# A change to a kernel

A Trainium2 kernel in Tile. Each change is traced through the code before it is run; then its result is given, and at the end why.

## The inputs

From the reference program:

~~~python
D_MODEL = 1024
BATCH = 1
SEQ = 1024
DEPTH = 1
HEAD_DIM = 64
RET_HEADS = 8
ATTN_HEADS = 8
ATTN_KV_HEADS = 2
ATTN_GROUP = ATTN_HEADS // ATTN_KV_HEADS
RET_WIDTH = RET_HEADS * HEAD_DIM
ATTN_WIDTH = ATTN_HEADS * HEAD_DIM
KV_WIDTH = ATTN_KV_HEADS * HEAD_DIM
MIX_WIDTH = RET_WIDTH + ATTN_WIDTH
IN_PROJ_WIDTH = 4 * RET_WIDTH + ATTN_WIDTH + 2 * KV_WIDTH
CHUNK = 128
WINDOW = 128
BLOCK = 128
PLE_DIM = 256
FFN_HIDDEN = ((8 * D_MODEL + 767) // 768) * 256
ALPHA = (2.0 * DEPTH) ** 0.25
BETA = (8.0 * DEPTH) ** -0.25
LN_EPS = 1e-5
GN_EPS = 1e-5
NEG_INF = -1e30
kernel_name = "hybrid_retention_swa_deepnorm_encoder"
_drawn_inputs = setup_inputs
def setup_inputs(seed: int = 0) -> dict:
    key = jax.random.key(seed)
    ks = jax.random.split(key, 18)
    nrm = lambda k, shape, scale: jax.random.normal(k, shape, jnp.float32) * scale
    base_log2 = -5.0 - jnp.arange(RET_HEADS, dtype=jnp.float32)
    return {
        "x": nrm(ks[0], (BATCH, SEQ, D_MODEL), 1.0),
        "p": nrm(ks[1], (DEPTH, BATCH, SEQ, PLE_DIM), 1.0),
        "w_in": nrm(ks[2], (DEPTH, D_MODEL, IN_PROJ_WIDTH), D_MODEL ** -0.5),
        "ret_decay_fwd": base_log2[None] + nrm(ks[3], (DEPTH, RET_HEADS), 0.1),
        "ret_decay_bwd": base_log2[None] + nrm(ks[4], (DEPTH, RET_HEADS), 0.1),
        "ret_gn_gain": 1.0 + nrm(ks[5], (DEPTH, RET_WIDTH), 0.02),
        "attn_sink": nrm(ks[6], (DEPTH, ATTN_HEADS), 0.5),
        "w_out": nrm(ks[7], (DEPTH, MIX_WIDTH, D_MODEL), BETA * MIX_WIDTH ** -0.5),
        "ln1_gain": 1.0 + nrm(ks[8], (DEPTH, D_MODEL), 0.02),
        "ln1_bias": nrm(ks[9], (DEPTH, D_MODEL), 0.02),
        "w_ffn_gate": nrm(ks[10], (DEPTH, D_MODEL, FFN_HIDDEN), D_MODEL ** -0.5),
        "w_ffn_up": nrm(ks[11], (DEPTH, D_MODEL, FFN_HIDDEN), D_MODEL ** -0.5),
        "w_ffn_down": nrm(ks[12], (DEPTH, FFN_HIDDEN, D_MODEL), BETA * FFN_HIDDEN ** -0.5),
        "w_ple_proj": nrm(ks[13], (DEPTH, PLE_DIM, D_MODEL), BETA * PLE_DIM ** -0.5),
        "w_ple_gate": nrm(ks[14], (DEPTH, D_MODEL, D_MODEL), D_MODEL ** -0.5),
        "ln2_gain": 1.0 + nrm(ks[15], (DEPTH, D_MODEL), 0.02),
        "ln2_bias": nrm(ks[16], (DEPTH, D_MODEL), 0.02),
    }
def setup_inputs(seed=0):
    import zlib
    import numpy as np
    out = dict(_drawn_inputs(seed))
    spreads = {}
    factors = {'ret_gn_gain': 8.0,
     'attn_sink': 8.0,
     'ln1_gain': 2.96,
     'ln1_bias': 2.809,
     'ln2_gain': 2.864,
     'ln2_bias': 2.858}
    for name, (base, spread) in spreads.items():
        noise = np.random.default_rng([zlib.crc32(name.encode()), seed]).standard_normal(out[name].shape)
        drawn = base * np.exp(spread * noise) if base else spread * noise
        out[name] = __import__('jax').numpy.asarray(drawn.astype(out[name].dtype))
    for name, factor in factors.items():
        out[name] = (out[name] * factor).astype(out[name].dtype)
    return out
~~~

## The kernel

This version passes the check below.

~~~python
import concourse.bass as bass
import concourse.tile as tile
from concourse import mybir
F32 = mybir.dt.float32
F32R = mybir.dt.float32r
AF = mybir.ActivationFunctionType
ALU = mybir.AluOpType
AX = mybir.AxisListType
PSUM = bass.MemoryType.PSUM
P = 128
S = 1024
D = 1024
KT = D // P
NT = S // P
HF = 512
NPAIR = 4
HID = 2816
NHID = HID // P
ALPHA = 2.0 ** 0.25
EPS = 1e-5
NKT = 3 * P
C_ID, C_DP, C_DN, C_MF, C_MB, C_BD = 0, 128, 256, 384, 512, 640
C_QF, C_QB, C_BASE = 768, 896, 1024
C_KF, C_KB, C_MH, C_TWO = 1408, 1409, 1410, 1411
C_W = 1412
def layer(tc, xT, xn, w_first, w_mt, w_rv, w_out, w_pg, w_pe, pT, w_gu, w_dn,
          consts, dec_b, dec_c, sink, gng, lnp, out):
    nc = tc.nc
    act, dve, pool, pe, sp = nc.scalar, nc.vector, nc.gpsimd, nc.tensor, nc.sync
    import contextlib
    es = contextlib.ExitStack()
    ent = es.enter_context
    cp = ent(tc.tile_pool(name="cp", bufs=1))
    big = ent(tc.tile_pool(name="big", bufs=1))
    wp = ent(tc.tile_pool(name="wp", bufs=4))
    ps = ent(tc.tile_pool(name="ps", bufs=2, space=PSUM))
    uid = [0]
    def nm(s):
        uid[0] += 1
        return f"{s}{uid[0]}"
    def bank(tag, shape=(P, HF)):
        return ps.tile(list(shape), F32, tag=tag, bufs=NB[tag], name=nm("b" + tag))
    NB = {"mm": 2, "s": 2, "t": 2, "o": 2}
    ring = [t for k in range(4) for t in NB if k < NB[t]]
    rot = [0]
    def anybank(shape=(P, HF)):
        rot[0] += 1
        return bank(ring[rot[0] % 8], shape)
    def split(raw, hi, lo):
        act.activation(hi, raw, AF.Copy)
        dve.tensor_tensor(lo, raw, hi.bitcast(F32), ALU.subtract)
    def mm3(o, lh, ll, rh, rl, start, stop):
        pe.matmul(o, lh, rh, start=start, stop=False)
        pe.matmul(o, lh, rl, start=False, stop=False)
        pe.matmul(o, ll, rh, start=False, stop=stop)
    last = {}
    def cmm(key, *args, **kw):
        ins = pe.matmul(*args, **kw)
        if key in last:
            tc.add_manual_dep(ins.ins, last[key], mybir.DependencyInfo(
                mybir.DependencyClass.NoSync, mybir.DependencyReason.DATA), reason="accumulation order")
        last[key] = ins.ins.name
    def rawt(w):
        return wp.tile([P, w], F32, tag="raw", bufs=2, name=nm("raw"))
    def unit(src, pl=None, tag="w", cut=1):
        r = rawt(HF)
        sp.dma_start(r, src)
        t = (pl or wp).tile([P, 2, HF], F32R, tag=tag, bufs=4, name=nm("w"))
        split(r, t[:, 0, :], t[:, 1, :])
        return t
    def unit2(src, pl=None, tag="w"):
        r = rawt(2 * HF)
        sp.dma_start(r, src)
        ts = []
        for i in range(2):
            t = (pl or wp).tile([P, 2, HF], F32R, tag=tag, bufs=4, name=nm("w"))
            split(r[:, i * HF:(i + 1) * HF], t[:, 0, :], t[:, 1, :])
            ts.append(t)
        return ts
    def big8(tag):
        return big.tile([P, 2, S], F32R, tag=tag, bufs=4, name=nm("H"))
    bp = es.enter_context(contextlib.ExitStack())
    bpool = bp.enter_context(tc.tile_pool(name="bp", bufs=1))
    def bt(shape, tag, bufs=None, dt=F32):
        return bpool.tile(list(shape), dt, tag=tag, bufs=bufs, name=nm(tag))
    xr4 = bt([P, 4, S], "rv")
    xraw = [xr4[:, k, :] for k in range(4)] + [bt([P, S], t) for t in ("kdec", "pt", "qq", "av")]
    xs = []
    st = {}
    for (m, h), t in zip([(m, h) for m in range(4) for h in range(2)], [t for t in ("mm", "t", "s", "o") for _ in range(NB[t])]):
        st[m, h] = bank(t)
    wf = []
    for kt in range(KT):
        r = xraw[kt]
        xt = big8(f"H{kt // 4}")
        if kt == 0:
            w0 = rawt(2 * HF)
            sp.dma_start(w0[:, :HF], w_first[0][:, :HF])
            for h in range(2):
                sl = slice(h * HF, (h + 1) * HF)
                sp.dma_start(r[:, sl], xT[kt][:, sl])
            sp.dma_start(w0[:, HF:], w_first[0][:, HF:])
            wf = []
            for j in range(2):
                wt_ = wp.tile([P, 2, HF], F32R, tag="w", bufs=4, name=nm("w"))
                wr = w0[:, j * HF:(j + 1) * HF]
                dve.tensor_copy(wt_[:, 0, :], wr)
                dve.tensor_tensor(wt_[:, 1, :], wr, wt_[:, 0, :].bitcast(F32), ALU.subtract)
                wf.append(wt_)
        else:
            if kt % 2 == 0:
                wf = unit2(w_first[kt // 2])
            sp.dma_start(r, xT[kt])
        w = wf[kt % 2]
        for h in range(2):
            sl = slice(h * HF, (h + 1) * HF)
            split(r[:, sl], xt[:, 0, sl], xt[:, 1, sl])
        xs.append(xt)
        for m, h in ([(m, h) for m in range(4) for h in range(2)] if kt else [(m, h) for h in range(2) for m in range(4)]):
            sl = slice(h * HF, (h + 1) * HF)
            mm3(st[m, h], w[:, 0, m * P:(m + 1) * P], w[:, 1, m * P:(m + 1) * P],
                xt[:, 0, sl], xt[:, 1, sl], kt == 0, kt == KT - 1)
    cst = cp.tile([P, C_W], F32, name="cst")
    sp.dma_start(cst, consts)
    ident = cst[:, C_ID:C_ID + P]
    skb = cp.tile([P, 8], F32, name="skb")
    sp.dma_start(skb, sink.partition_broadcast(P))
    gn = cp.tile([P, 4], F32, name="gn")
    sp.dma_start(gn, gng)
    rr = cp.tile([P, 24], F32, name="rr")
    sp.dma_start(rr[:, 0:16], dec_b.partition_broadcast(P))
    for h in range(2):
        sp.dma_start(rr[64 * h:64 * h + 64, 16:24], dec_c[h].partition_broadcast(64))
    lt = cp.tile([P, 4, 24], F32, name="lt")
    t_, u_, d_, m_ = (lt[:, i, :] for i in range(4))
    pool.tensor_tensor(t_, cst[:, C_TWO:C_TWO + 1].to_broadcast([P, 24]), rr, ALU.pow)
    dve.tensor_scalar(u_, t_, -1.0, 1.0, ALU.mult, ALU.add)
    act.activation(rr, u_, AF.Ln)
    dve.tensor_scalar(d_, u_, 1.0, None, ALU.subtract)
    dve.tensor_scalar(m_, d_, 0.0, None, ALU.is_equal)
    dve.tensor_tensor(d_, d_, m_, ALU.subtract)
    dve.tensor_tensor(rr, rr, m_, ALU.subtract)
    dve.reciprocal(m_, d_)
    dve.tensor_tensor(rr, rr, m_, ALU.mult)
    lg = cp.tile([P, 24], F32, name="lg")
    dve.scalar_tensor_tensor(lg, rr, -1.0, t_, ALU.mult, ALU.mult)
    kd = cp.tile([P, 2, 8], F32, name="kd")
    act.activation(kd[:, 0, :], lg[:, 0:8], AF.Exp, scale=cst[:, C_KF:C_KF + 1])
    act.activation(kd[:, 1, :], lg[:, 8:16], AF.Exp, scale=cst[:, C_KB:C_KB + 1])
    cd = cp.tile([P, 8], F32, name="cd")
    act.activation(cd, lg[:, 16:24], AF.Exp, scale=float(P))
    def slope(i, g):
        return 2.0 ** -(i + 4 * g + 1)
    def ev_rk(b, rk, h):
        act.activation(rk[:, h * HF:(h + 1) * HF], b, AF.Copy, scale=0.125)
    def ev_rq(b, rq, h):
        dve.tensor_copy(rq[:, h * HF:(h + 1) * HF], b)
    def ev_aq(b, qs, h, i):
        sl = slice(h * HF, (h + 1) * HF)
        for g in range(2):
            sc_ = 0.125 / slope(i, g)
            a = slice(64 * g, 64 * g + 64)
            z = slice(64 * (1 - g), 64 * (1 - g) + 64)
            act.activation(qs[g][a, sl], b[a], AF.Copy, scale=sc_)
            dve.scalar_tensor_tensor(qs[g][z, sl], b[a], sc_, qs[g][a, sl].bitcast(F32), ALU.mult, ALU.subtract)
    def new_pair():
        return (bt([P, S], "rkq", 3), bt([P, S], "rkq", 3),
                [bt([P, S], "aq", 3, F32R) for _ in range(2)])
    pairs = [new_pair()]
    k1 = [bt([P, S], f"k1{g}", dt=F32R) for g in range(2)]
    klo = bt([P, S], "klo", dt=F32R)
    for h in range(2):
        ev_rk(st[0, h], pairs[0][0], h)
        ev_rq(st[1, h], pairs[0][1], h)
    for h in range(2):
        sl = slice(h * HF, (h + 1) * HF)
        b = st[2, h]
        for g in range(2):
            a = slice(64 * g, 64 * g + 64)
            z = slice(64 * (1 - g), 64 * (1 - g) + 64)
            act.activation(k1[g][a, sl], b[a], AF.Copy)
            dve.tensor_tensor(klo[a, sl], b[a], k1[g][a, sl].bitcast(F32), ALU.subtract)
            act.activation(k1[g][z, sl], b[a], AF.Copy)
    for h in range(2):
        ev_aq(st[3, h], pairs[0][2], h, 0)
    def mtile(idx, evac):
        w = unit2(w_mt[idx])
        for h in range(2):
            sl = slice(h * HF, (h + 1) * HF)
            b = bank("mm")
            for kt in range(KT):
                c = slice((kt % 4) * P, (kt % 4 + 1) * P)
                wk = w[kt // 4]
                mm3(b, wk[:, 0, c], wk[:, 1, c], xs[kt][:, 0, sl], xs[kt][:, 1, sl], kt == 0, kt == KT - 1)
            evac(b, h)
    av = bt([P, NT, P], "av")
    def ev_av(b, h):
        tmp = bt([P, HF], "ym", 2)
        dve.tensor_copy(tmp, b)
        tb = bank("t", (P, 4, P))
        for j in range(4):
            pe.transpose(tb[:, j, :], tmp[:, j * P:(j + 1) * P], ident)
        act.activation(av[:, 4 * h:4 * h + 4, :], tb, AF.Copy)
    rv = bt([P, NT, HF], "rv")
    def proj_rv():
        wr = []
        for kt in range(KT):
            r = rawt(HF)
            sp.dma_start(r, w_rv[kt])
            t = big.tile([P, 2, HF], F32R, tag="A", bufs=8, name=nm("A")) if kt < 6 else \
                bt([P, 2, HF], ("pt", "qq")[kt - 6], dt=F32R)
            split(r, t[:, 0, :], t[:, 1, :])
            wr.append(t)
        for t in range(NT):
            b = bank("mm")
            c = slice(t * P, (t + 1) * P)
            for kt in range(KT):
                mm3(b, xs[kt][:, 0, c], xs[kt][:, 1, c], wr[kt][:, 0, :], wr[kt][:, 1, :], kt == 0, kt == KT - 1)
            if t % 2:
                dve.tensor_copy(rv[:, t, :], b)
            else:
                act.activation(rv[:, t, :], b, AF.Copy)
    def retention_tables(i):
        qd = bt([P, 2, P], "qd")
        for d, c in ((0, C_QF), (1, C_QB)):
            act.activation(qd[:, d, :], cst[:, c:c + P], AF.Exp, scale=lg[:, 16 + 4 * d + i:17 + 4 * d + i])
        dt = bt([P, 2, P], "dt")
        for h in range(2):
            e = bt([P, 2, P], "sc", 3)
            act.activation(e[:, 0, :], cst[:, C_DP:C_DP + P], AF.Exp, scale=lg[:, 2 * i + h:2 * i + h + 1])
            act.activation(e[:, 1, :], cst[:, C_DN:C_DN + P], AF.Exp, scale=lg[:, 8 + 2 * i + h:9 + 2 * i + h])
            pool.tensor_tensor(e, e, cst[:, C_MF:C_MF + 2 * P].rearrange("p (a b) -> p a b", a=2), ALU.mult)
            pool.tensor_tensor(dt[:, h, :], e[:, 0, :], e[:, 1, :], ALU.add)
        return qd, dt
    def retention(i, y):
        rk, rq, _ = pairs[i]
        qd, dt = retention_tables(i)
        A = [bt([P, NT - 1, P], f"kv{d}") for d in range(2)]
        for hh in range(2):
            tb = bank("t", (P, 4, P))
            for j in range(4):
                n = 4 * hh + j
                pe.transpose(tb[:, j, :], rk[:, n * P:(n + 1) * P], ident)
            kdec = bt([P, 2, 4, P], "kdec")
            for d in range(2):
                dve.tensor_tensor(
                    kdec[:, d].rearrange("p n (h e) -> p n h e", h=2),
                    tb.rearrange("p n (h e) -> p n h e", h=2),
                    kd[:, d, 2 * i:2 * i + 2].unsqueeze(1).unsqueeze(3).to_broadcast([P, 4, 2, 64]),
                    ALU.mult)
            for d in range(2):
                b = bank("t", (P, 4, P))
                js = [j for j in range(4) if 4 * hh + j != (7, 0)[d]]
                for j in js:
                    n = 4 * hh + j
                    pe.matmul(b[:, j, :], kdec[:, d, j, :], rv[:, n, i * P:(i + 1) * P], start=True, stop=True)
                j0, j1 = js[0], js[-1] + 1
                dve.tensor_tensor(A[d][:, 4 * hh + j0 - d:4 * hh + j1 - d, :], b[:, j0:j1, :],
                                  cst[:, C_BD:C_BD + P].unsqueeze(1).to_broadcast([P, j1 - j0, P]), ALU.mult)
        for n in range(1, 7):
            dve.scalar_tensor_tensor(A[0][:, n, :], A[0][:, n - 1, :], cd[:, i:i + 1], A[0][:, n, :], ALU.mult, ALU.add)
            k = 6 - n
            dve.scalar_tensor_tensor(A[1][:, k, :], A[1][:, k + 1, :], cd[:, 4 + i:5 + i], A[1][:, k, :], ALU.mult, ALU.add)
        yms = []
        for hh in range(2):
            sl = slice(hh * HF, (hh + 1) * HF)
            pt = bt([P, 2, 4, P], "pt")
            for h in range(2):
                b = bank("s", (P, 4, P))
                for j in range(4):
                    c = slice((4 * hh + j) * P, (4 * hh + j + 1) * P)
                    pe.matmul(b[:, j, :], rk[64 * h:64 * h + 64, c], rq[64 * h:64 * h + 64, c], start=True, stop=True)
                dve.tensor_tensor(pt[:, h], b, dt[:, h, :].unsqueeze(1).to_broadcast([P, 4, P]), ALU.mult)
            qq = bt([P, 2, 4, P], "qq")
            for d in range(2):
                dve.tensor_tensor(qq[:, d], rq[:, sl].rearrange("p (n c) -> p n c", n=4),
                                  qd[:, d, :].unsqueeze(1).to_broadcast([P, 4, P]), ALU.mult)
            o = bank("o", (P, 4, P))
            for j in range(4):
                n = 4 * hh + j
                cr = [(qq[:, d, j, :], A[d][:, (n - 1, n)[d], :]) for d in range(2) if n != (0, 7)[d]]
                def inner(h, start, stop):
                    e = slice(64 * h, 64 * h + 64)
                    cmm(("r", i, hh), o[:, j, e], pt[:, h, j, :], rv[:, n, i * P + 64 * h:i * P + 64 * h + 64],
                              start=start, stop=stop)
                if len(cr) == 2:
                    cmm(("r", i, hh), o[:, j, :], *cr[0], start=True, stop=False)
                    inner(0, False, False)
                    inner(1, False, False)
                    cmm(("r", i, hh), o[:, j, :], *cr[1], start=False, stop=True)
                else:
                    for h in range(2):
                        e = slice(64 * h, 64 * h + 64)
                        cmm(("r", i, hh), o[:, j, e], cr[0][0], cr[0][1][:, e], start=True, stop=False)
                        inner(h, False, True)
            og = o.rearrange("p n (h e) -> p (n h) e", h=2)
            sm = bt([P, 3, 8], "sm", 2)
            dve.tensor_reduce(sm[:, 0, :], og, AX.X, ALU.add, negate=True)
            ym = bt([P, 8, 64], "ym", 2)
            dve.scalar_tensor_tensor(ym, sm[:, 0, :].unsqueeze(2).to_broadcast([P, 8, 64]), 1.0 / 64, og, ALU.mult, ALU.add)
            sq = bt([P, 8, 64], "sq", 2)
            act.activation(sq, ym, AF.Square)
            dve.tensor_reduce(sm[:, 1, :], sq, AX.X, ALU.add)
            dve.tensor_scalar(sm[:, 1, :], sm[:, 1, :], 1.0 / 64, EPS, ALU.mult, ALU.add)
            pool.tensor_tensor(sm[:, 2, :], sm[:, 1, :], cst[:, C_MH:C_MH + 1].to_broadcast([P, 8]), ALU.pow)
            dve.tensor_tensor(ym, ym, sm[:, 2, :].unsqueeze(2).to_broadcast([P, 8, 64]), ALU.mult)
            yms.append(ym.rearrange("p (n h) e -> p n (h e)", h=2))
        def tail():
            for hh in range(2):
                tb = bank("t", (P, 4, P))
                for j in range(4):
                    pe.transpose(tb[:, j, :], yms[hh][:, j, :], ident)
                act.activation(y[:, hh * HF:(hh + 1) * HF].rearrange("p (n c) -> p n c", n=4), tb, AF.Copy,
                               scale=gn[:, i:i + 1])
        return tail
    def attention(i, y):
        qs = pairs[i][2]
        sts, os = {}, {}
        def block(n):
            hh, j = divmod(n, 4)
            if j == 0:
                sts[hh] = bt([P, 4, 4, 2], "st", 2)
            st_ = sts[hh]
            lo, hi = max(n - 1, 0), min(n + 2, NT)
            nk = (hi - lo) * P
            tc0 = C_BASE + (lo - n + 1) * P
            qc = slice(n * P, (n + 1) * P)
            sc = [bt([P, NKT + 4], "sc", 3) for _ in range(2)]
            for g in range(2):
                pool.tensor_copy(sc[g][:, nk:nk + 1], skb[:, 2 * i + g:2 * i + g + 1])
            for g in range(2):
                a = slice(64 * g, 64 * g + 64)
                b = bank("s")
                pe.matmul(b[:, :nk], qs[g][:, qc], k1[g][:, lo * P:hi * P], start=True, stop=False)
                pe.matmul(b[:, :nk], qs[g][a, qc], klo[a, lo * P:hi * P], start=False, stop=True)
                dve.tensor_tensor_reduce(sc[g][:, :nk], cst[:, tc0:tc0 + nk], b[:, :nk], slope(i, g),
                                         skb[:, 2 * i + g:2 * i + g + 1], ALU.add, ALU.max, st_[:, 0, j, g:g + 1])
            dve.tensor_scalar(st_[:, 1, j, :], st_[:, 0, j, :], -1.0, None, ALU.mult)
            for g in range(2):
                act.activation(sc[g][:, :nk + 1], sc[g][:, :nk + 1], AF.Exp, bias=st_[:, 1, j, g:g + 1],
                               accum_out=st_[:, 2, j, g:g + 1])
            pts = []
            for g in range(2):
                tb = bank("t", (P, 4, P))
                for kb in range(hi - lo):
                    pe.transpose(tb[:, kb, :], sc[g][:, kb * P:(kb + 1) * P], ident)
                p_ = bt([P, 3, P], "ptr", 4)
                act.activation(p_[:, :hi - lo, :], tb[:, :hi - lo, :], AF.Copy)
                pts.append(p_)
            return lo, hi, pts
        def pv(n, lo, hi, pts):
            hh, j = divmod(n, 4)
            if j == 0:
                os[hh] = bank("o", (P, 4, P))
            for kb in range(hi - lo):
                for g in range(2):
                    cmm(("a", i, hh), os[hh][64 * g:64 * g + 64, j, :], av[:, lo + kb, 64 * g:64 * g + 64],
                        pts[g][:, kb, :], start=kb == 0, stop=kb == hi - lo - 1)
        def finish(hh):
            yv = y[:, hh * HF:(hh + 1) * HF].rearrange("p (n c) -> p n c", n=4)
            act.activation(yv, os[hh], AF.Copy)
            st_ = sts[hh]
            dve.reciprocal(st_[:, 3], st_[:, 2])
            rb = bt([P, 4, 2, 64], "sq", 2)
            pool.tensor_copy(rb, st_[:, 3].unsqueeze(3).to_broadcast([P, 4, 2, 64]))
            tb = bank("t", (P, 4, P))
            for j in range(4):
                pe.transpose(tb[:, j, :], rb[:, j].rearrange("p g e -> p (g e)"), ident)
            dve.tensor_tensor(yv, yv, tb, ALU.mult)
        held = None
        for n in range(NT):
            got = block(n)
            if held is not None:
                pv(n - 1, *held)
                if n == 5:
                    finish(0)
            held = got
        def tail():
            pv(NT - 1, *held)
            finish(1)
        return tail
    ys = [None] * 8
    def ytile(k):
        ys[k] = big.tile([P, S], F32, tag="A", bufs=8, name=nm("y"))
        return ys[k]
    def project(i):
        pr = new_pair()
        pairs.append(pr)
        mtile(3 * i - 2, lambda b, h: ev_rk(b, pr[0], h))
        mtile(3 * i - 1, lambda b, h: ev_rq(b, pr[1], h))
        mtile(3 * i, lambda b, h: ev_aq(b, pr[2], h, i))
    def ev_rg(i):
        def f(b, h):
            s = bt([P, HF], "sq", 2)
            sl = slice(h * HF, (h + 1) * HF)
            act.activation(s, b, AF.Silu)
            dve.tensor_tensor(ys[2 * i][:, sl], ys[2 * i][:, sl], s, ALU.mult)
        return f
    def gate(i):
        mtile(10 + i, ev_rg(i))
    mtile(0, ev_av)
    ta = attention(0, ytile(1))
    proj_rv()
    ta()
    tr = retention(0, ytile(0))
    project(1)
    tr()
    for i in range(1, NPAIR):
        tr = retention(i, ytile(2 * i))
        ta = attention(i, ytile(2 * i + 1))
        if i < 3:
            project(i + 1)
            ta()
            tr()
            gate(i - 1)
        else:
            gate(2)
            ta()
            tr()
            gate(3)
    bp.close()
    cpool = ent(tc.tile_pool(name="cpool", bufs=1, reuse_waits="tile"))
    def ct(shape, tag, bufs=None, dt=F32):
        return cpool.tile(list(shape), dt, tag=tag, bufs=bufs, name=nm(tag))
    order = [0, 1, 2, 3, 4, 5, 7, 6]
    yT = []
    for n, k in enumerate(order):
        t = big8(f"H{n // 4}")
        split(ys[k], t[:, 0, :], t[:, 1, :])
        yT.append(t)
    def load_ln(k):
        r = []
        for j in range(2):
            g = ct([P, D], "ln", 2)
            sp.dma_start(g, lnp[2 * k + j].partition_broadcast(P))
            r.append(g)
        return r
    accs, stts = [], []
    def load_x(t):
        if t == 2:
            xr = [ct([P, HF], "sg", 2) for _ in range(2)]
        else:
            r = rawt(D)
            xr = [r[:, h * HF:(h + 1) * HF] for h in range(2)]
        for h in range(2):
            sp.dma_start(xr[h], xn[t, h])
        return xr
    def zpart(t, h, b, xr):
        dve.scalar_tensor_tensor(accs[t][:, h * HF:(h + 1) * HF], xr[h], ALPHA, b, ALU.mult, ALU.add)
        ln_stats(t, h)
    def ln_stats(t, h):
        dve.bn_stats(stts[t][:, 6 * h:6 * h + 6], accs[t][:, h * HF:(h + 1) * HF])
    def ln_rstd(t):
        stt = stts[t]
        dve.bn_aggr(stt[:, 12:14], stt[:, 0:12])
        dve.tensor_scalar(stt[:, 14:15], stt[:, 13:14], EPS, None, ALU.add)
        pool.tensor_tensor(stt[:, 15:16], stt[:, 14:15], cst[:, C_MH:C_MH + 1], ALU.pow)
    def ln1_apply(t):
        stt = stts[t]
        ln_rstd(t)
        dve.scalar_tensor_tensor(accs[t], accs[t], stt[:, 12:13], ln1[0], ALU.subtract, ALU.mult)
        dve.scalar_tensor_tensor(accs[t], accs[t], stt[:, 15:16], ln1[1], ALU.mult, ALU.add)
    hT = [None, None]
    def to_hT(t):
        hh = hT[t // 4]
        tt = slice((t % 4) * P, (t % 4 + 1) * P)
        for q in range(2):
            tb = anybank((P, 4, P))
            for j in range(4):
                k = 4 * q + j
                pe.transpose(tb[:, j, :], accs[t][:, k * P:(k + 1) * P], ident)
            act.activation(hh[:, 0, 4 * q:4 * q + 4, tt], tb, AF.Copy)
            dve.tensor_tensor(hh[:, 1, 4 * q:4 * q + 4, tt], tb, hh[:, 0, 4 * q:4 * q + 4, tt].bitcast(F32), ALU.subtract)
        act.activation(accs[t], accs[t], AF.Copy, scale=ALPHA)
    wo = []
    for kt in range(4):
        wo.append(unit2(w_out[kt], *((wp, "w") if kt < 2 else (cpool, "u"))))
    wbig = ct([P, 4, 2, 2, HF], "h1", dt=F32R)
    for kt in range(4):
        r = rawt(2 * HF)
        sp.dma_start(r, w_out[4 + kt])
        for j in range(2):
            split(r[:, j * HF:(j + 1) * HF], wbig[:, kt, j, 0, :], wbig[:, kt, j, 1, :])
        wo.append([wbig[:, kt, j] for j in range(2)])
    def outp(b, t, h, kt):
        c = slice(t * P, (t + 1) * P)
        w = wo[kt][h]
        mm3(b, yT[kt][:, 0, c], yT[kt][:, 1, c], w[:, 0, :], w[:, 1, :], kt == 0, kt == KT - 1)
    def new_acc():
        accs.append(big.tile([P, D], F32, tag="A", bufs=8, name=nm("acc")))
        stts.append(ct([P, 16], "stt", 8))
    bs = {(t, h): bank(ring[2 * t + h]) for t in range(4) for h in range(2)}
    for kt in range(KT):
        for t in range(4):
            for h in range(2):
                outp(bs[t, h], t, h, kt)
    ln1 = load_ln(0)
    for t in range(4):
        new_acc()
        xr = load_x(t)
        for h in range(2):
            zpart(t, h, bs[t, h], xr)
    hT[0] = ct([P, 2, KT, HF], "h0", dt=F32R)
    for t in range(4, NT):
        new_acc()
        bb = [anybank() for _ in range(2)]
        for kt in range(KT):
            for h in range(2):
                outp(bb[h], t, h, kt)
        ln1_apply(t - 4)
        to_hT(t - 4)
        xr = load_x(t)
        for h in range(2):
            zpart(t, h, bb[h], xr)
    for t in range(4, NT):
        ln1_apply(t)
    hT[1] = ct([P, 2, KT, HF], "h1", dt=F32R)
    for t in range(4, NT):
        to_hT(t)
    def ple(h):
        sl = slice(h * HF, (h + 1) * HF)
        wpg = []
        for k in range(4):
            wpg += unit2(w_pg[h, k], *((wp, "w") if k % 2 == 0 else (cpool, "u")))
        wpe = big8("H1")
        r = ct([P, D], "ln", 2)
        sp.dma_start(r, w_pe[h])
        split(r, wpe[:, 0, :], wpe[:, 1, :])
        for t in range(NT):
            r = ct([P, 2 * P], "pr", 2)
            sp.dma_start(r, pT[t])
            pt = ct([P, 2, 2 * P], "p", 1, F32R)
            split(r, pt[:, 0, :], pt[:, 1, :])
            hh = hT[t // 4]
            tt = slice((t % 4) * P, (t % 4 + 1) * P)
            b2 = anybank()
            for k in range(2):
                c = slice(k * P, (k + 1) * P)
                mm3(b2, pt[:, 0, c], pt[:, 1, c], wpe[:, 0, k * HF:(k + 1) * HF], wpe[:, 1, k * HF:(k + 1) * HF], k == 0, k == 1)
            b = anybank()
            for kt in range(KT):
                w = wpg[kt]
                mm3(b, hh[:, 0, kt, tt], hh[:, 1, kt, tt], w[:, 0, :], w[:, 1, :], kt == 0, kt == KT - 1)
            sg = ct([P, HF], "sg", 2)
            act.activation(sg, b, AF.Sigmoid)
            dve.tensor_tensor(sg, sg, b2, ALU.mult)
            dve.tensor_tensor(accs[t][:, sl], accs[t][:, sl], sg, ALU.add)
    groups = [list(range(2 * g, 2 * g + 2)) for g in range(9)] + [list(range(18, 22))]
    def gate_up(j):
        wg = unit2(w_gu[j, 0])
        wu = unit2(w_gu[j, 1], cpool, "u")
        at = big8("H0")
        for h in range(2):
            sl = slice(h * HF, (h + 1) * HF)
            bb = []
            for w in (wg, wu):
                b = anybank()
                for kt in range(KT):
                    c = slice((kt % 4) * P, (kt % 4 + 1) * P)
                    wk = w[kt // 4]
                    mm3(b, wk[:, 0, c], wk[:, 1, c], hT[h][:, 0, kt, :], hT[h][:, 1, kt, :], kt == 0, kt == KT - 1)
                bb.append(b)
            sg = ct([P, HF], "sg", 2)
            act.activation(sg, bb[0], AF.Silu)
            dve.tensor_tensor(sg, sg, bb[1], ALU.mult)
            split(sg, at[:, 0, sl], at[:, 1, sl])
        return at
    def down_w(j):
        r = ct([P, D], "ln", 2)
        sp.dma_start(r, w_dn[j])
        t = big8("H1")
        split(r, t[:, 0, :], t[:, 1, :])
        return t
    def down(ats, wds, last):
        n = len(ats)
        for t in range(NT):
            c = slice(t * P, (t + 1) * P)
            for h in range(2):
                sl = slice(h * HF, (h + 1) * HF)
                b = anybank()
                for k in range(n):
                    mm3(b, ats[k][:, 0, c], ats[k][:, 1, c], wds[k][:, 0, sl], wds[k][:, 1, sl], k == 0, k == n - 1)
                dve.tensor_tensor(accs[t][:, sl], accs[t][:, sl], b, ALU.add)
                if last:
                    ln_stats(t, h)
            if last and t:
                ln2_apply(t - 1)
        if last:
            ln2_apply(NT - 1)
    def ln2_apply(t):
        ln_rstd(t)
        stt = stts[t]
        if t == NT - 1:
            for h in range(2):
                sl = slice(h * HF, (h + 1) * HF)
                a = accs[t][:, sl]
                dve.scalar_tensor_tensor(a, a, stt[:, 12:13], ln2[0][:, sl], ALU.subtract, ALU.mult)
                dve.scalar_tensor_tensor(a, a, stt[:, 15:16], ln2[1][:, sl], ALU.mult, ALU.add)
                sp.dma_start(out[t][:, sl], a)
        else:
            dve.scalar_tensor_tensor(stt[:, 14:15], stt[:, 12:13], -1.0, stt[:, 15:16], ALU.mult, ALU.mult)
            a = accs[t]
            act.activation(a, a, AF.Identity, bias=stt[:, 14:15], scale=stt[:, 15:16])
            dve.tensor_tensor(a, a, ln2[0], ALU.mult)
            pool.tensor_tensor(a, a, ln2[1], ALU.add)
            sp.dma_start(out[t], a)
    prev = None
    for g, grp in enumerate(groups):
        ats = [gate_up(j) for j in grp]
        if prev is not None:
            down(*prev, False)
        prev = (ats, [down_w(j) for j in grp])
        if g == 0:
            ple(0)
        elif g == 1:
            ple(1)
    ln2 = load_ln(1)
    down(*prev, True)
    es.close()
def const_table():
    import numpy as np
    c = np.zeros((P, C_W), np.float32)
    s = np.arange(P, dtype=np.float32)[:, None]
    k = np.arange(P, dtype=np.float32)[None, :]
    c[:, C_ID:C_ID + P] = np.eye(P)
    c[:, C_DP:C_DP + P] = np.maximum(k - s, 0)
    c[:, C_DN:C_DN + P] = np.maximum(s - k, 0)
    c[:, C_MF:C_MF + P] = k >= s
    c[:, C_MB:C_MB + P] = k <= s
    c[:, C_BD:C_BD + P] = (k // 64) == (s // 64)
    c[:, C_QF:C_QF + P] = k + 1
    c[:, C_QB:C_QB + P] = P - k
    d = np.abs(np.arange(NKT, dtype=np.float32)[None, :] - P - s)
    c[:, C_BASE:C_BASE + NKT] = np.where(d <= P, -d, np.float32(-1e33))
    c[:, C_KF] = P - 1 - s[:, 0]
    c[:, C_KB] = s[:, 0]
    c[:, C_MH] = -0.5
    c[:, C_TWO] = 2.0
    return c
def kernel(**inputs):
    import numpy as np
    import concourse.bacc as bacc
    from concourse.bass_utils import run_bass_kernel_spmd
    a = {k: np.asarray(v) for k, v in inputs.items()}
    w = a["w_in"][0]
    RQ, RK, RV, RG, AQ, AK, AV = 0, 512, 1024, 1536, 2048, 2560, 2688
    def cols(c, n=P):
        return w[:, c:c + n]
    def aqt(i):
        return np.concatenate([cols(AQ + 64 * i, 64), cols(AQ + 64 * (4 + i), 64)], axis=1)
    def mt(m):
        return m.reshape(KT, P, P).transpose(1, 0, 2).reshape(P, KT * P)
    x = a["x"][0]
    wo = a["w_out"][0]
    rows = []
    for i in range(4):
        rows.append(wo[i * P:(i + 1) * P])
        rows.append(np.concatenate([wo[512 + 64 * i:576 + 64 * i], wo[768 + 64 * i:832 + 64 * i]], axis=0))
    mts = [mt(cols(AV))]
    for i in range(1, 4):
        mts += [mt(cols(RK + i * P)), mt(cols(RQ + i * P)), mt(aqt(i))]
    mts += [mt(cols(RG + i * P)) for i in range(4)]
    wg, wu = a["w_ffn_gate"][0], a["w_ffn_up"][0]
    df, db = a["ret_decay_fwd"][0], a["ret_decay_bwd"][0]
    sk = a["attn_sink"][0]
    arrays = {
        "xT": x.T.reshape(KT, P, S),
        "xn": x.reshape(NT, P, 2, HF).transpose(0, 2, 1, 3),
        "w_first": np.concatenate([cols(RK), cols(RQ), cols(AK), aqt(0)], axis=1).reshape(4, 2, P, HF).transpose(0, 2, 1, 3).reshape(4, P, 2 * HF),
        "w_mt": np.stack(mts),
        "w_rv": cols(RV, 512).reshape(KT, P, HF),
        "w_out": np.stack([rows[k] for k in (0, 1, 2, 3, 4, 5, 7, 6)]),
        "w_pg": a["w_ple_gate"][0].reshape(4, 2, P, 2, HF).transpose(3, 0, 2, 1, 4).reshape(2, 4, P, 2 * HF),
        "w_pe": a["w_ple_proj"][0].reshape(2, P, 2, HF).transpose(2, 1, 0, 3).reshape(2, P, 2 * HF),
        "pT": a["p"][0, 0].reshape(NT, P, 2, P).transpose(0, 3, 2, 1).reshape(NT, P, 2 * P),
        "w_gu": np.stack([np.stack([mt(wg[:, j * P:(j + 1) * P]), mt(wu[:, j * P:(j + 1) * P])]) for j in range(NHID)]),
        "w_dn": a["w_ffn_down"][0].reshape(NHID, P, D),
        "consts": const_table(),
        "dec_b": np.concatenate([df, db]),
        "dec_c": np.stack([np.concatenate([df[h::2], db[h::2]]) for h in range(2)]),
        "sink": np.stack([sk[:4], sk[4:]], axis=1).reshape(8),
        "gng": a["ret_gn_gain"][0].reshape(4, P).T,
        "lnp": np.concatenate([a["ln1_gain"], a["ln1_bias"], a["ln2_gain"], a["ln2_bias"]], axis=0),
    }
    nc = bacc.Bacc("TRN2", target_bir_lowering=False, num_devices=1, dynamic_dma_scratch_size=1024)
    feed, args = {}, {}
    for k, v in arrays.items():
        v = np.ascontiguousarray(v)
        feed["in_" + k] = v
        args[k] = nc.dram_tensor("in_" + k, v.shape, mybir.dt.from_np(v.dtype), kind="ExternalInput").ap()
    args["out"] = nc.dram_tensor("out_y", (NT, P, D), F32, kind="ExternalOutput").ap()
    with tile.TileContext(nc) as tc:
        layer(tc, **args)
    r = run_bass_kernel_spmd(nc, [feed], core_ids=[0])
    return r.results[0]["out_y"].reshape(1, S, D)
~~~

## The check

Each version is built for the chip and then run in the instruction-level simulator with its race detector on. The run must end, and the outputs must be finite and agree with the reference within bounds. A version can fail by a data race, a semaphore race, a deadlock, NaN or inf, wrong values, a read of memory that it has not written, or a refusal by the build. The simulator fills memory that was never written with NaN and refuses most reads of bytes that still belong to an earlier tile. Tile gives a tile its slot at its first write; tiles of one tag take their slots in the order in which the code first writes them, while other ready work may be reordered; a deadlock over slots is found when the kernel is built. The race detector takes semaphore waits and drains, with what follows from them, as order. Queue order serves between TensorE's matmuls and transposes, except in the row-tile case below; on another engine it does not order a compute instruction's write after an earlier compute instruction's read, whatever the distance. It also counts as data races, when nothing orders them, two engines on one PSUM bank and 32-partition quadrant, reads included; two matmuls from different row tiles of one tiling mode into one bank and quadrant; and two Pool instructions in which different Q7 cores both read or both write the same 16 partitions, the cores being counted from each operand's start partition. A wait on an engine's compute instruction covers its earlier compute instructions. Most reads of SBUF or PSUM bytes last written under another tensor's name are refused, padding included.

## Change 1, to the kernel above

~~~diff
--- before.py
+++ after.py
@@ -40,7 +40,7 @@
         return f"{s}{uid[0]}"
     def bank(tag, shape=(P, HF)):
         return ps.tile(list(shape), F32, tag=tag, bufs=NB[tag], name=nm("b" + tag))
-    NB = {"mm": 2, "s": 2, "t": 2, "o": 2}
+    NB = {"mm": 1, "s": 2, "t": 3, "o": 2}
     ring = [t for k in range(4) for t in NB if k < NB[t]]
     rot = [0]
     def anybank(shape=(P, HF)):
~~~

### Trace

1. One hunk: `NB` goes from mm 2, s 2, t 2, o 2 to mm 1, s 2, t 3, o 2. It touches the `bufs` of the PSUM tags in pool `ps`, the list `ring`, `anybank`, the tags of `st`, and `bs`.

2. Space. Every bank tile is `(P, HF)` or `(P, 4, P)` fp32, 2048 bytes per partition, one bank. 1+2+3+2 = 8. The Trainium skill ("PSUM — Partial Sum Buffer") gives 8 banks of 2 KiB per partition, so the total fits exactly.

3. `ring`. k=0: mm, s, t, o. k=1: s, t, o. k=2: t. k=3: none. The list is [mm, s, t, o, s, t, o, t], length 8, so `ring[rot[0] % 8]` and `ring[2 * t + h]` (largest 7) stay in range.

4. `st`. The tag list over ("mm", "t", "s", "o") becomes [mm, t, t, t, s, s, o, o]: st[0,0]=mm; st[0,1], st[1,0], st[1,1]=t; st[2,*]=s; st[3,*]=o. All eight are live over kt 0..7, and each tag holds exactly its `bufs`. Release comes from `ev_rk`, `ev_rq`, the k1 loop and `ev_aq`, which write SBUF only and need no bank. Each group has a bank to itself, opened by `start=kt == 0`.

5. Single "mm" slot in `mtile`. Can h=1 need the slot while h=0's release depends on something behind h=1?
- `mtile(0, ev_av)`: h=0 takes the slot after `ev_rk(st[0,0])`. `dve.tensor_copy(tmp, b)` is the last reader and needs only a "ym" slot (2 slots, first use). The transposes go to a "t" bank; then h=1 takes mm.
- `project(i)`: `ev_rk`/`ev_rq` write "rkq" (3 slots). In project(1), rk1 takes the third slot. rq1 needs rk0 released, whose readers all lie in the body of `retention(0)`, earlier in the code. Those use t, s, o, plus `rv`, finished by `proj_rv` earlier. For project(3), rk3 waits on rq1, rq3 on rk2: both read earlier.
- `ev_aq`: "aq" has 3 slots. qs1[0] takes the third, qs1[1] waits on qs0[0], last read in `block(7)` of `attention(0)`. In project(2), qs2[0] waits on qs0[1] and qs2[1] on qs1[0], read in the blocks of `attention(1)` just before.
- `gate(i)`: `ev_rg` reads b by Silu into "sq" (2 slots). Earlier "sq" tiles: the `sq` in retention, read by `tensor_reduce`; `rb`, read by transposes into "t"; an earlier gate's `s`, read by `dve.tensor_tensor`. `gate(2)` at i=3 precedes `ta()`, but the preceding "sq" tiles (retention(3)'s second, `finish(0)`'s `rb`) have their readers earlier in the code. The second `s` waits at most on those.
Each release rests on earlier code only, so no cycle forms.

6. `proj_rv`: t=0..7 each take `bank("mm")`, 24 matmuls, then one copy to `rv[:, t, :]`. Trip 0 waits for `ev_av` h=1's copy; trip 4 for trip 3's `dve.tensor_copy`; trip 7 for trip 6's activation. `rv` shares tag "rv" with `xr4`, whose readers are the `split` calls of the first loop. The held attention state (`os[1]` in "o", two "ptr" tiles) uses no mm. The trips serialise without blocking.

7. Tag "t" gains a slot. In `retention` it serves `tb`, then two `b`, with `tb` released after the `kdec` writes. A third slot removes waits only on slot reuse; two live tiles still sit in different banks.

8. `bs`: (0,0)=mm, (0,1)=s, (1,0)=t, (1,1)=o, (2,0)=s, (2,1)=t, (3,0)=o, (3,1)=t. Counts mm 1, s 2, t 3, o 2, equal to `NB`. The mm tile waits on `gate(3)` h=1's Silu. All eight are read by `zpart` in the t=0..3 loop, which takes no bank.

9. `anybank` after that, `rot` from 1.
- t=4: bb = ring[1]=s, ring[2]=t; `to_hT(0)` takes o, s. Live: s 2, t 1, o 1.
- t=5: bb = t, o; `to_hT(1)` takes t (ring[7]), mm (ring[0]). Live at most t 2, o 1, mm 1.
- t=6 and t=7 repeat these. `bb` is released by `zpart` after `to_hT`, so the question is whether `to_hT` needs a tag that `bb` fills: s 2 of 2, t 2 of 3, and mm is never in `bb`. It does not.
- `to_hT(4..7)`: one bank at a time, rot reaches 24.
- `gate_up` and `ple` hold two consecutive ring entries: (s,t), (o,s), (t,o), (t,mm). `down` takes 16 per call, one at a time, so parity stays. No pair is mm twice; the mm tile recurs every 8 calls, its readers (`dve.tensor_tensor(sg, sg, bb[1], ...)` or the Sigmoid on `b`) long before in the code.

10. Values and bank sharing. No instruction is added or removed, and no operand changes shape or engine. Tile orders each slot reuse after the release of the earlier tile, and every group begins with `start` true, so stale written-bits in a reused bank are cleared.

11. Weighing. Space, indices and the two eight-bank phases match the new counts. The riskiest access is the second `b = bank("mm")` in `mtile` on the single slot; `evac(b, h)` closes it, standing inside the h loop before the next allocation and depending only on earlier code. The version is expected to pass.

Verdict before the run: it passes the check (chance of passing: 90 in 100).

### Result

The version deadlocked.

~~~text
DeadlockException: Deadlock detected!
Tile ln1253_8859 (needed by I-8860, InstDMACopy from kernel.py::435) is waiting for a slot of tag 'ln' of pool 'cpool' (bufs=2); all of that tag's slots are held by ln1249_8849, ln1251_8854.
Tile H1250_8851 (needed by I-8852, InstActivation from kernel.py::50) is waiting for a slot of tag 'H1' of pool 'big' (bufs=4); all of that tag's slots are held by H1174_8195, H1176_8200, H1246_8841, H1248_8846.
Tile H1209_8473 (needed by I-8527, InstActivation from kernel.py::50) is waiting for a slot of tag 'H0' of pool 'big' (bufs=4); all of that tag's slots are held by H1137_7827, H1150_7954, H1183_8219, H1196_8346.
Tile sg1225_8651 (needed by I-8652, InstActivation from kernel.py::564) is waiting for a slot of tag 'sg' of pool 'cpool' (bufs=2); all of that tag's slots are held by sg1212_8524, sg1215_8579.
Tile bmm1236_8767 (needed by I-8768, InstMatmult from kernel.py::53) is waiting for a slot of tag 'mm' of pool 'ps' (bufs=1); all of that tag's slots are held by bmm1227_8681.
Tile bt1259_8931 (needed by I-8932, InstMatmult from kernel.py::53) is waiting for a slot of tag 't' of pool 'ps' (bufs=3); all of that tag's slots are held by bt1223_8601, bt1226_8656, bt1256_8878.
Tile bo1260_8946 (needed by I-8947, InstMatmult from kernel.py::53) is waiting for a slot of tag 'o' of pool 'ps' (bufs=2); all of that tag's slots are held by bo1224_8626, bo1257_8893.
Tile bs1263_9007 (needed by I-9008, InstMatmult from kernel.py::53) is waiting for a slot of tag 's' of pool 'ps' (bufs=2); all of that tag's slots are held by bs1255_8863, bs1258_8908.
If the tiles on a line above must be live at the same time, raise bufs= for their tag or give some of them another tag.
  line 692, in kernel: with tile.TileContext(nc) as tc:
~~~

## Trying a fix

Counting `nm` calls back, H1137 and H1150 are gate_up(16) and (17), H1183 and H1196 are (18) and (19). H1209, for gate_up(20), waits for an H0 slot that only `down` of group 8 frees, and that call stands after gate_up(21). Unwritten H1209 keeps sg1212 and sg1215, so sg1225 waits and gate_up(21) keeps bt1223, bo1224, bt1226, bmm1227. That `down` owns banks 1229 to 1244; its eighth, bmm1236, needs mm, now one slot, held by bmm1227. The old NB left one free bank per tag. The change to `"mm": 1` exposed a release resting on later code, which step 9 missed. The repair must put `down` before the third H0 tile of a group; reordering `ring` would leave the dependence.

~~~diff
--- before.py
+++ after.py
@@ -607,7 +607,8 @@
     prev = None
     for g, grp in enumerate(groups):
-        ats = [gate_up(j) for j in grp]
+        ats = [gate_up(j) for j in grp[:2]]
         if prev is not None:
             down(*prev, False)
+        ats += [gate_up(j) for j in grp[2:]]
         prev = (ats, [down_w(j) for j in grp])
         if g == 0:
~~~

Gate_up(20) and (21) now follow the `down` that reads group 8, so their H0 slots, sg tiles and banks wait on earlier code only. Groups of two are unchanged. The four H0 and four H1 tiles of the last group still fit, and additions into `accs` keep their order. NB and space stay the same. The remaining risk is a fault in the new bank assignment that the build failure hid; no such path shows. Chance of passing: 93 in 100.

The patched version passed the check.

The pass confirms that with `down(*prev, False)` ahead of the third `gate_up` the build completes and the values hold under mm 1, s 2, t 3, o 2; the patched version was not run on a chip. It cures the fault and keeps the whole change. It gives up only the place in the code of the last group's third and fourth `gate_up` ahead of `down`. No other entry of `groups` exceeds two. The word "must" in the try is too strong: an order of `ring` in which the banks held by the stalled code leave a slot of every tag would let that `down` run ahead, although the dependence on later code would stay.

## Why change 1 failed

The rule comes from how Tile gives slots: tiles of one tag take them in code order, so code whose slots are freed only by later code completes only if that later code can run ahead, with a slot in every tag that it uses that the stalled code does not hold.

The original met this at the last group only by its ring, which was mm, s, t, o repeated. `rot` before the fourth `gate_up` there is 24+84+32+128 = 268, but in that ring any four banks in a row are one of each tag, so its four banks were one of each tag whatever `rot` was.

On a chip. The build stops while the instructions are being ordered, so no program exists and nothing reaches a chip.

On a chip. The build stops while the instructions are being ordered, so no program exists and nothing reaches a chip.

The trace in hindsight. Step 9 went wrong at its end: "the mm tile recurs every 8 calls, its readers (`dve.tensor_tensor(sg, sg, bb[1], ...)` or the Sigmoid on `b`) long before in the code." It assumed that a reader earlier in the code can always run, and it did not follow the `groups` loop through its last trip.

Two `at` tiles in `prev` plus four from `range(18, 22)` make six H0 tiles against `bufs=4` in `big8`. That count would have shown the dependence on later code. Four banks are held there, not the two that the step counted.

The ring, the pairs and `rot` = 24 are right. Step 11 ranked `mtile` as the riskiest place; it was the (t, mm) pair that step 9 had listed. The patched version keeps that pair and makes the step's assumption true, since the last group's third and fourth `gate_up` no longer need a later `down`.

To carry over. When the slots of a tag are cut, such as a PSUM tag in a rotating ring, first look for places where another tag is over-subscribed so that later code must run ahead of earlier code. Work out, in a ring with the real rotation index, which slots the stalled code holds there, and check that each tag leaves a slot for the code that must run ahead; or move the code that frees the slots ahead of the code that needs them.
